# A change to a kernel

A Trainium2 kernel in raw Bass. Each change is traced through the code before it is run; then its result is given, and at the end why.

## The inputs

From the reference program:

~~~python
D_MODEL = 1024
BATCH = 1
SEQ = 256
DEPTH = 2
CTX_LEN = 256
GRID_W = 64
N_MOD = 9
D_FF = 2816
FFN_RES = 0.5
POOL_WIDTH = 256
POOL_WINDOWS = (2, 4, 8, 16)
POOL_GROUP = POOL_WIDTH // 4
DN_HEADS = 4
DN_DK = 64
DN_DV = 64
DN_CONV = 5
DN_CHUNK = 64
DN_QK = DN_HEADS * DN_DK
DN_VW = DN_HEADS * DN_DV
DN_CONV_CH = 2 * DN_QK + DN_VW
ATT_HEADS = 8
ATT_KV = 2
ATT_GROUP = ATT_HEADS // ATT_KV
ATT_HD = 64
ATT_BLOCK = 128
ROPE_BASE = 10000.0
N_BRANCH = 3
MIX_WIDTH = POOL_WIDTH + DN_VW + ATT_HEADS * ATT_HD
IN_SPLITS = (POOL_WIDTH, DN_CONV_CH, DN_VW, 4 * DN_HEADS,
             ATT_HEADS * ATT_HD, ATT_KV * ATT_HD, ATT_KV * ATT_HD, N_BRANCH * D_MODEL)
IN_COLS = POOL_WIDTH + DN_CONV_CH + DN_VW + 4 * DN_HEADS + ATT_HEADS * ATT_HD + 2 * ATT_KV * ATT_HD + N_BRANCH * D_MODEL
kernel_name = "hybrid_pool_deltanet_gqa_prefix_dit"
F32 = jnp.float32
_drawn_inputs = setup_inputs
def setup_inputs(seed: int = 0) -> dict:
    key = jax.random.key(seed)
    ks = iter(jax.random.split(key, 40))
    D = D_MODEL
    nrm = lambda shape, scale: jax.random.normal(next(ks), shape, F32) * scale
    gain = lambda shape: 1.0 + nrm(shape, 0.02)
    a_log = jnp.log(jax.random.uniform(next(ks), (DEPTH, 2, DN_HEADS), F32, 1.0, 16.0))
    dt = jnp.exp(jax.random.uniform(next(ks), (DEPTH, 2, DN_HEADS), F32, np.log(1e-3), np.log(1e-1)))
    dt_bias = dt + jnp.log(-jnp.expm1(-dt))
    w_branch = jnp.concatenate([nrm((DEPTH, POOL_WIDTH, D), POOL_WIDTH ** -0.5),
                                nrm((DEPTH, DN_VW, D), DN_VW ** -0.5),
                                nrm((DEPTH, ATT_HEADS * ATT_HD, D), (ATT_HEADS * ATT_HD) ** -0.5)], axis=1)
    return {
        "x": nrm((BATCH, SEQ, D), 1.0),
        "c": nrm((BATCH, D), 1.0),
        "ctx": nrm((BATCH, CTX_LEN, D), 1.0),
        "c_ctx": nrm((D,), 1.0),
        "w_ada": nrm((DEPTH, D, N_MOD * D), 0.5 * D ** -0.5),
        "b_ada": nrm((DEPTH, N_MOD * D), 0.02),
        "norm_ffn1": gain((DEPTH, D)),
        "w_ffn1_in": nrm((DEPTH, D, 2 * D_FF), D ** -0.5),
        "w_ffn1_out": nrm((DEPTH, D_FF, D), D_FF ** -0.5),
        "norm_mix": gain((DEPTH, D)),
        "w_in": nrm((DEPTH, D, IN_COLS), D ** -0.5),
        "pool_w": nrm((DEPTH, 4, POOL_GROUP, POOL_GROUP), POOL_GROUP ** -0.5),
        "pool_scale": gain((DEPTH, POOL_WIDTH)),
        "dn_conv": nrm((DEPTH, DN_CONV, DN_CONV_CH), DN_CONV ** -0.5),
        "dn_a_log": a_log,
        "dn_dt_bias": dt_bias,
        "dn_norm": gain((DEPTH, DN_DV)),
        "q_norm": gain((DEPTH, ATT_HD)),
        "k_norm": gain((DEPTH, ATT_HD)),
        "w_branch": w_branch,
        "w_out": nrm((DEPTH, D, D), D ** -0.5),
        "norm_ffn2": gain((DEPTH, D)),
        "w_ffn2_in": nrm((DEPTH, D, 2 * D_FF), D ** -0.5),
        "w_ffn2_out": nrm((DEPTH, D_FF, D), D_FF ** -0.5),
        "norm_final": gain((D,)),
    }
def setup_inputs(seed=0):
    import zlib
    import numpy as np
    out = dict(_drawn_inputs(seed))
    spreads = {}
    factors = {'norm_ffn1': 8.0,
     'norm_mix': 8.0,
     'pool_scale': 8.0,
     'dn_norm': 8.0,
     'q_norm': 8.0,
     'k_norm': 8.0,
     'norm_ffn2': 8.0,
     'norm_final': 2.794}
    for name, (base, spread) in spreads.items():
        noise = np.random.default_rng([zlib.crc32(name.encode()), seed]).standard_normal(out[name].shape)
        drawn = base * np.exp(spread * noise) if base else spread * noise
        out[name] = __import__('jax').numpy.asarray(drawn.astype(out[name].dtype))
    for name, factor in factors.items():
        out[name] = (out[name] * factor).astype(out[name].dtype)
    return out
~~~

## The kernel

This version passes the check below. Parts that the changes do not touch are left out, as marked.

~~~python
from contextlib import ExitStack
import numpy as np
import concourse.bass as bass
from concourse import mybir
F32 = mybir.dt.float32
F32R = mybir.dt.float32r
ACT = mybir.ActivationFunctionType
ALU = mybir.AluOpType
AXX = mybir.AxisListType.X
P = 128
D = 1024
KD = D // P
LAT, CTX = 256, 256
TOK = LAT + CTX
TT = TOK // P
DEPTH = 2
FF = 2816
KF = FF // P
GRID_W = 64
WINDOWS = (2, 4, 8, 16)
HEADS = 4
HD = 64
QH = 8
TAPS = 5
EPS = 1e-6
N_MOD = 9
ADA = N_MOD * KD
OFF_POOL, OFF_QKV, OFF_Z, OFF_BA, OFF_AQ, OFF_AK, OFF_AV, OFF_GATE = 0, 256, 1024, 1280, 1296, 1808, 1936, 2064
CHUNKS = ((0, 6), (6, 12), (12, 17), (17, 22))
N_FFN = 2 * KF + 4 * KD
N_PROJ = 16
N_MIX = N_PROJ + 4 * KD + KD
FFN_BASE = (0, N_FFN + N_MIX, 2 * N_FFN + N_MIX, 3 * N_FFN + 2 * N_MIX)
MIX_BASE = (N_FFN, 3 * N_FFN + N_MIX)
FFN_STAGE = (0, 2, 3, 5)
# ... lines 36 to 41 stand in the diff
ADA_FIRST = 2 * KD
ADA_REST = DEPTH * ADA - ADA_FIRST
ADA_ROUNDS = (KF + KD - 2, KF + 1, KF // 2 + 2)
ADA_BASE = (0, KF + KD - 2, 2 * KF + KD - 1)
assert 2 * sum(ADA_ROUNDS) == ADA_REST
V_ADA, V_N1, V_NM, V_N2, V_PS, V_CONV, V_DN, V_QN, V_KN = 0, 72, 80, 88, 96, 98, 128, 129, 130
N_VEC = 131
LEVELS = (16, 32, 64)
SUB = LEVELS[0]
QUAD = 2 * SUB
PREP_UNITS = ((6, 6), (5, 6))
SPREAD, PACKED = 5, 2
NAT = (4 * QH, 2 * QH)
N_GATE = 3 * KD
GATE_BLOCK, BRANCH_BLOCK = N_PROJ, N_PROJ + N_GATE
SUM_POINTS, NORM_POINTS, LAST_POINTS = 3, 9, 2
LAST_UNITS = (4, 6)
Y_ORDER = (0, 1, 4, 5, 6, 7, 2, 3)
Y_EARLY = 6
POOL_POINTS = (4, 2)
QKV_TILES = (2, 3, 4, 5, 0, 1)
PREP_POINTS = 4
SCAN_UNITS = ((1, 2, 0, 2, 0, 2, 0), (2, 3, 2, 3, 0, 3, 0))
SCAN_POINTS = len(SCAN_UNITS[0])
DELTA_POINTS = PREP_POINTS + 1 + SCAN_POINTS
NORM_ORDER = (4, 5, 6, 7, 8, 0, 1, 2, 3)
def gate_plan(l):
    units = [KD] * SUM_POINTS + [2] * NORM_POINTS + [2] * POOL_POINTS[l] + [(1, 2)[l]] * NAT[l]
    rest = N_GATE * KD - sum(units) - sum(LAST_UNITS) - 2 * sum(SCAN_UNITS[l])
    for w in range(2):
        n = rest * (w + 1) // 2 - rest * w // 2
        units += [PREP_UNITS[l][w]] * PREP_POINTS + [n - PREP_UNITS[l][w] * PREP_POINTS] + list(SCAN_UNITS[l])
    units += LAST_UNITS
    return [sum(units[:i]) for i in range(len(units) + 1)]
def gates_finished(l, p):
    if p < 0 or p + 1 >= len(gate_plan(l)):
        return range(0)
    return range(gate_plan(l)[p] // KD, gate_plan(l)[p + 1] // KD)
def pool_point(l, i):
    return SUM_POINTS + NORM_POINTS + i
def head_point(l, n):
    return pool_point(l, POOL_POINTS[l]) + n
def delta_point(l, w, i):
    return head_point(l, NAT[l]) + w * DELTA_POINTS + i
C_ID, C_SWAP, C_HEADS = 0, 128, 256
N_KEEP = 384
C_TRI, C_LV = N_KEEP, N_KEEP + 256
C_COS = C_LV + len(LEVELS) * 2 * 64
C_SIN = C_COS + LAT
C_MIN = C_SIN + LAT
C_LOW = C_MIN + 2 * P
C_HALF = C_LOW + SUB * SUB
N_CONST = N_KEEP + 2 * D
C_IDR = C_HALF + 8
assert C_IDR + P <= N_CONST
NEVER = -2.0 ** 100
def build_program(nc, a):
    with ExitStack() as ctx:
        def sb(name, shape, dt=F32, at=ctx):
            return at.enter_context(nc.sbuf_tensor(name, shape, dt))
        def sem(name):
            return ctx.enter_context(nc.semaphore(name))
        class Signal:
            def __init__(self, name, *per_layer):
                self.sem = sem(name)
                self.before = [sum(per_layer[:i]) for i in range(len(per_layer))]
            def at(self, layer, n):
                return self.before[layer] + n
        ones = sb("ones", [P, P])
        eps_col = sb("eps_col", [P, 1])
        one_col = sb("one_col", [P, 1])
        vecs = sb("vecs", [P, DEPTH, N_VEC])
        nfin = sb("nfin", [P, KD])
        c_in = sb("c_in", [P, KD, 2])
        c_act = sb("c_act", [P, KD, 2])
        ada_sum = sb("ada_sum", [P, 4])
        scale_first = sb("scale_first", [P, KD, 2])
        sb("pad_rows", [P, 8])
# ... lines 120 to 127 stand in the diff
        w_hi = sb("w_hi", [P, RING, KD * P], F32R)
        ada = sb("ada", [P, 2, KD * P])
        buf_a = sb("buf_a", [P, 2, TOK])
        buf_b = sb("buf_b", [P, 2, TOK])
        rms = sb("rms", [P, TOK])
        inv = sb("inv", [P, TOK])
        consts = sb("consts", [P, N_KEEP])
        with ExitStack() as s:
            c_wide = sb("c_wide", [P, 2, D], at=s)
        with ExitStack() as s:
            masks_r = sb("masks_r", [P, N_CONST - N_KEEP], F32R, at=s)
        ident_r = masks_r[:, C_IDR - N_KEEP:C_IDR - N_KEEP + P]
        masks = sb("masks", [P, N_CONST - N_KEEP])
        gate_sums = nc.dram_tensor("gate_sums", (DEPTH, N_GATE, P, TOK), F32, kind="Internal")
        mod_rest = sb("mod_rest", [P, ADA_REST // 2, 4])
        mod = sb("mod", [P, DEPTH, ADA, 2])
        gain = sb("gain", [P, DEPTH, 3, KD, 2])
        ident = consts[:, C_ID:C_ID + P]
        swap = consts[:, C_SWAP:C_SWAP + P]
        head_ones = consts[:, C_HEADS:C_HEADS + P]
        cos = masks[:, C_COS - N_KEEP:C_COS - N_KEEP + LAT]
        sin = masks[:, C_SIN - N_KEEP:C_SIN - N_KEEP + LAT]
        def tri(d):
            return masks[:, d * P:(d + 1) * P]
        low_mask = masks[:, C_LOW - N_KEEP:C_HALF - N_KEEP]
        def side_rows(z):
            return masks[:, C_HALF - N_KEEP + 2 + z:C_HALF - N_KEEP + 3 + z]
        def minus_rows(h, r):
            return masks[r, C_HALF - N_KEEP + 4 + h:C_HALF - N_KEEP + 5 + h]
        def half_rows(h, r):
            return masks[r, C_HALF - N_KEEP + 2 + h:C_HALF - N_KEEP + 3 + h]
        def mask_never(d):
            return masks_r[:, C_MIN - N_KEEP + d * P:C_MIN - N_KEEP + (d + 1) * P].rearrange(
                "p (o n) -> p o n", o=1).to_broadcast([P, 4, P])
        def mask_level(i):
            return masks[:, C_LV - N_KEEP + i * P:C_LV - N_KEEP + (i + 1) * P].rearrange(
                "p (z o n) -> p z o n", z=2, o=1).to_broadcast([P, 2, 4, 64])
        with ExitStack() as s:
            ada_first = sb("ada_first", [P, ADA_FIRST, KD * P], at=s)
# ... lines 167 to 174 stand in the diff
        qkvT = sb("qkvT", [P, 6, TOK], at=mixer)
        s = ExitStack()
        pre = sb("pre", [P, 2, 2, LAT + 4], at=s)
        conv = sb("conv", [P, 2, TOK], at=s)
        kT = sb("kT", [P, TOK], at=s)
        v_nat = sb("v_nat", [P, TT, P], at=s)
        pool_nat = sb("pool_nat", [P, TT, 2 * P], at=s)
        pool_mats = sb("pool_mats", [P, 2, 4, LAT], at=s)
        pooled = sb("pooled", [P, 2, 2, LAT], at=s)
        prob = sb("prob", [P, 2, TOK], at=s)
        probT = sb("probT", [P, 2, TOK], at=s)
        w_pool = sb("w_pool", [P, 2, HD], at=s)
        ba_rowsT = sb("ba_rowsT", [P, TOK], at=s)
        sb("pad_ba", [P, 2416], at=s)
        ba_raw = sb("ba_raw", [P, KD * P], at=s)
        ba_hi = sb("ba_hi", [P, KD * P], F32R, at=s)
        ba_lo = sb("ba_lo", [P, KD * P], F32R, at=s)
        s.close()
        s = ExitStack()
        k_nat = sb("k_nat", [P, TT, 2 * P], at=s)
        amT = sb("amT", [P, 16, P], at=s)
        tm = sb("tm", [P, 16, P], at=s)
        qkm = sb("qkm", [P, 16, P], at=s)
        q_dec = sb("q_dec", [P, 2, TOK], at=s)
        em = sb("em", [P, 2, 4, P], at=s)
        eg = sb("eg", [P, 2, 4, P], at=s)
        wT = sb("wT", [P, 2, TT, P], at=s)
        state = sb("state", [P, 2, 2, HD], at=s)
        vnew = sb("vnew", [P, 2, 2, HD], at=s)
        ba = sb("ba", [P, TT, 16], at=s)
        ba_rows = sb("ba_rows", [P, 16], at=s)
        beta = sb("beta", [P, TT, 8], at=s)
        beta_minus = sb("beta_minus", [P, TT, 8], at=s)
        gdt = sb("gdt", [P, TT, 8], at=s)
        g_abs = sb("g_abs", [P, TT, 8], at=s)
        g_log = sb("g_log", [P, TT, 8], at=s)
        neg_a = sb("neg_a", [P, 8], at=s)
        g_cum = sb("g_cum", [P, 2, TT, 4], at=s)
        g_exp = sb("g_exp", [P, 2, TT, 4], at=s)
        g_end = sb("g_end", [P, 2, TT, 4], at=s)
        g_state = sb("g_state", [P, 2, 2, TT], at=s)
        stat = sb("stat", [P, 2, 4], at=s)
        g_minus = sb("g_minus", [P, 2, TT, 4], at=s)
        sb("pad", [P, 104], at=s)
        um = sb("um", [P, 16, P], at=s)
        xm = sb("xm", [P, 16, HD], at=s)
        vd_nat = sb("vd_nat", [P, TT, 2 * P], at=s)
        y = sb("y", [P, KD, TOK], at=s)
        s.close()
        oT = qkvT[:, 4:6, :]
        ke = xm
        sub = xm[:, :, :].rearrange("p q n -> p (q n)")
        sub_pack, sub_sum, sub_t, sub_raw = sub[:, 0:512], sub[:, 0:256], sub[:, 256:512], sub[:, 512:1024]
        sub_part, sub_back = sub_raw, sub_raw
        quads = [slice(q * QUAD, (q + 1) * QUAD) for q in range(P // QUAD)]
        def packed(h, q):
            r = quads[q]
            out = []
            for e in range(2):
                c = q * QUAD + e * SUB
                to = sub_pack[r, :].rearrange("p (i z t e) -> p e z t i", z=2, t=8, e=2)[:, e, :, 4 * h:4 * h + 4, :]
                old = amT[r, 4 * h:4 * h + 4, c:c + SUB].rearrange("p (o t) n -> p o t n", o=1)
                out.append((to, old.to_broadcast([QUAD, 2, 4, SUB]), minus_rows(e, r)))
            return out
        def sub_halves(r0, rows, c0, cols, row_step=SUB, col_step=1):
            return bass.AP(xm, 2 * P + r0 * SUB + c0, [[8 * P, P], [(SUB + 1) * SUB // 2, 2], [row_step, rows], [col_step, cols]])
        def sub_terms(at, left):
            if left:
                return bass.AP(xm, at, [[8 * P, P], [SUB, SUB // 2], [0, SUB // 2], [1, SUB // 2]])
            return bass.AP(xm, at, [[8 * P, P], [0, SUB // 2], [1, SUB // 2], [SUB, SUB // 2]])
        def turned_back(q, h):
            r = quads[q]
            c = q * QUAD + h * SUB
            return (tm[r, :, c:c + SUB], sub_back[r, :].rearrange("p (x t h) -> p t x h", t=16, h=2)[:, :, :, h],
                    half_rows(h, r))
        def t_mat(d, q):
            return tm[:, 8 * (1 - d) + q, :]
        def t_old(b, q, n):
            return bass.AP(tm, q * P + b, [[16 * P, P], [8 * P - b, 2], [2 * b, n * 64 // b], [1, b]])
        def t_bank(d, h):
# ... lines 255 to 266 left out
        ps = ctx.enter_context(nc.psum_tensor("ps", [P, 8, 512], F32))
# ... lines 268 to 272 left out
        s_raw = [sem(f"raw_loaded{i}") for i in range(RING)]
# ... lines 274 to 434 left out
        def proj_bank(n):
            return n if n < RING else n % 2
# ... lines 437 to 459 left out
        def _(sp):
# ... lines 461 to 470 left out
            def load(j, b, src, cols=KD * P, wait=True):
                if wait:
                    sp.wait_ge(s_pe, b - RING + 1)
                sp.dma_start(raw[:, j, 0:cols], src).then_inc(s_raw[j], 16)
            def ffn(f):
# ... lines 476 to 481 left out
                with sp.Fori(1 if f == 0 else 0, KF // 2) as it:
                    up(it)
                with sp.Fori(0, KD) as i:
                    for j, (k0, k1) in enumerate(CHUNKS):
                        load(j, b0 + 2 * KF + 4 * i + j, a["w_down"][f, i, :, k0 * P:k1 * P], (k1 - k0) * P)
            def mix(l):
# ... lines 488 to 499 left out
                for n in range(RING):
# ... lines 501 to 508 left out
                for n in range(RING, N_PROJ):
                    load(n % RING, b0 + n, a["w_proj"][l, n])
                for g in range(N_GATE + 4):
                    src = a["w_gate"][l, g] if g < N_GATE else a["w_merge"][l, g - N_GATE]
                    load(g % RING, b0 + GATE_BLOCK + g, src)
# ... lines 514 to 518 left out
                for m in range(4, 2 * KD):
                    src = a["w_merge"][l, m] if m < KD else a["w_out"][l, m - KD]
                    load(m % RING, b0 + BRANCH_BLOCK + m, src)
# ... lines 522 to 534 left out
        def _(pool):
# ... lines 536 to 632 left out
            with pool.Fori(1, KF) as r:
                load_ada(r)
            for k in range(KD):
                if k < KD - 2:
                    load_ada(KF + k)
# ... lines 638 to 652 left out
        def _(act):
# ... lines 654 to 669 left out
            def cast(j, cols=KD * P):
                return act.activation(w_hi[:, j % RING, 0:cols], raw[:, j, 0:cols], ACT.Copy)
            def landed(j, base, it=0):
                act.wait_ge(s_raw[j], 16 * (base // RING + 1) + 16 * it)
            def norm(s, l, which, n):
# ... lines 675 to 698 left out
                for k in range(KD):
# ... lines 700 to 707 left out
                    act.activation(h_hi[:, k, 0:n], buf_b[:, k % 2, 0:n], ACT.Copy).then_inc(s_hhi, 1)
                    if k == KD - 3 and s in FFN_STAGE:
                        casts(2, 4)
            def split_norm(s, l, which):
# ... lines 712 to 732 left out
                def upper(p, k):
                    c = part_cols(s, p, TOK)
                    act.wait_ge(s_act, shifted[k])
                    act.activation(h_hi[:, k, c], norm_slot(k)[:, c], ACT.Copy).then_inc(s_hhi, 1)
# ... lines 737 to 759 left out
            def ffn(f):
                n = n_tok(f)
                b0, p0 = FFN_BASE[f], f * KF
                def finish(q, j):
# ... lines 764 to 766 left out
                    def upper():
                        act.wait_ge(s_mul, p0 + q + 1)
                        act.activation(a_hi[:, q, 0:n], buf_b[:, j, 0:n], ACT.Copy).then_inc(s_ahi, 1)
                    return silu, upper
                def pair(q, j, it=0):
                    silu, upper = finish(q - 1, 1 - j)
                    silu()
                    for m in range(2):
                        landed(2 * (1 - j) + m, b0 + RING, it)
# ... lines 776 to 778 left out
                def down(i, j):
                    k0, k1 = CHUNKS[j]
                    landed(j, b0 + 2 * KF, i)
# ... lines 782 to 784 left out
                with act.Fori(0, KF // 2 - 1) as it:
                    pair(2 * it + 1, 1, it)
                    pair(2 * it + 2, 0, it)
                silu, upper = finish(KF - 2, 0)
# ... lines 789 to 792 left out
                silu, upper = finish(KF - 1, 1)
# ... lines 794 to 797 left out
                with act.Fori(1, KD) as i:
                    for j in range(RING):
                        down(i, j)
            def mixer_act(l):
# ... lines 802 to 831 left out
                def block(n):
                    landed(n % RING, b0 + n - n % RING)
                    cast(n % RING).then_inc(s_hi, 1)
# ... lines 835 to 862 left out
                def y_upper(j):
                    k = Y_ORDER[j]
                    act.activation(a_hi[:, KD + k, 0:no], y[:, k, 0:no], ACT.Copy).then_inc(yhi.sem, 1)
                for n in range(N_PROJ + 3):
                    if n >= RING:
# ... lines 868 to 1038 left out
                for i in range(KD):
# ... lines 1040 to 1043 left out
                    act.activation(a_hi[:, i, 0:no], buf_b[:, 0, 0:no], ACT.Copy).then_inc(mhi.sem, 1)
# ... lines 1045 to 1060 left out
        def _(vec):
# ... lines 1062 to 1098 left out
            def norm(s, n, final=False):
# ... lines 1100 to 1122 left out
                for k in range(KD):
# ... lines 1124 to 1126 left out
                    vec.tensor_tensor(h_lo[:, k, 0:n], buf_b[:, k % 2, 0:n], h_hi[:, k, 0:n].bitcast(F32),
# ... lines 1128 to 1130 left out
            def split_norm(s):
# ... lines 1132 to 1164 left out
                def rest(p, k):
                    c = part_cols(s, p, TOK)
                    vec.wait_ge(s_hhi, KD * part(s, p) + k + 1)
                    vec.tensor_tensor(h_lo[:, k, c], norm_slot(k)[:, c], h_hi[:, k, c].bitcast(F32),
# ... lines 1169 to 1202 left out
            def lower(j, b, cols=KD * P):
                vec.wait_ge(s_hi, b + 1)
                vec.tensor_tensor(w_lo[:, j % RING, 0:cols], raw[:, j, 0:cols],
                                  w_hi[:, j % RING, 0:cols].bitcast(F32), ALU.subtract).then_inc(s_lo, 1)
# ... lines 1207 to 1212 left out
            def ffn(f):
                n, l, which = n_tok(f), f // 2, 2 * (f % 2)
                b0, p0 = FFN_BASE[f], f * KF
# ... lines 1216 to 1220 left out
                def hidden_lower(q, j):
                    vec.wait_ge(s_ahi, p0 + q + 1)
                    vec.tensor_tensor(a_lo[:, q, 0:n], buf_b[:, j, 0:n], a_hi[:, q, 0:n].bitcast(F32),
# ... lines 1224 to 1246 left out
                bd = b0 + 2 * KF
# ... lines 1248 to 1253 left out
                with vec.Fori(0, KF // 2 - 1) as it:
# ... lines 1255 to 1257 left out
                multiply(KF - 2, 0)
                if f < 3:
                    r = r0 + (KF - 2 if f < 2 else KF // 2 - 1)
                    modulate(r, 0)
                    modulate(r, 1)
                hidden_lower(KF - 2, 0)
                down(0, 1)
                multiply(KF - 1, 1)
                hidden_lower(KF - 1, 1)
                if f == 0:
                    modulations(0, 2, 3)
                if f < 2:
                    modulate(r0 + KF - 1, 0)
                    modulate(r0 + KF - 1, 1)
                down(0, 2)
                down(0, 3)
                if f == 0:
                    modulate(KF, 0)
                    modulate(KF, 1)
# ... lines 1277 to 1288 left out
                turn(0, 1, KF + 1 if f == 0 else ADA_BASE[1] + KF if f == 1 else ADA_BASE[2] + KF // 2 if f == 2 else None)
                with vec.Fori(1, KD // 2 - 1) as it:
                    turn(it, 0, KF + 2 * it if f == 0 else None)
                    turn(it, 1, KF + 2 * it + 1 if f == 0 else None)
                turn(KD // 2 - 1, 0, ADA_BASE[2] + KF // 2 + 1 if f == 2 else None)
# ... lines 1294 to 1299 left out
            def mixer_vec(l):
# ... lines 1301 to 1322 left out
                def gates(p):
                    for g in gates_finished(l, p - 1):
                        lower((g + 3) % RING, b0 + GATE_BLOCK + g + 3)
                for n in range(N_PROJ + 3):
                    if n >= RING:
                        lower(n % RING, b0 + n)
# ... lines 1329 to 1508 left out
                def y_lower(j):
                    k = Y_ORDER[j]
                    vec.wait_ge(yhi.sem, yhi.at(l, j + 1))
                    vec.tensor_tensor(a_lo[:, KD + k, 0:no], y[:, k, 0:no], a_hi[:, KD + k, 0:no].bitcast(F32),
                                      ALU.subtract).then_inc(ylo.sem, 1)
                for w in range(2):
# ... lines 1515 to 1528 left out
                    for i, b in enumerate(LEVELS):
# ... lines 1530 to 1539 left out
                        for n in late[i:i + 1]:
                            lower(n % RING, b0 + n)
# ... lines 1542 to 1607 left out
                for i in range(KD):
# ... lines 1609 to 1614 left out
                    lower((i + 3) % RING, bm + i + 3)
                    vec.wait_ge(mhi.sem, mhi.at(l, i + 1))
                    vec.tensor_tensor(a_lo[:, i, 0:no], buf_b[:, 0, 0:no], a_hi[:, i, 0:no].bitcast(F32),
                                      ALU.subtract).then_inc(mlo.sem, 1)
                bo = bm + KD
                for i in range(KD if l else SPLIT_OUT):
                    vec.wait_ge(s_pe, bo + i + 1)
                    add_to_x(i, 7 * i if i < 2 else 4 + i % 2, no, l, 1).then_inc(outd.sem, 1)
                    if i + 3 < KD:
                        lower((i + 3) % RING, bo + i + 3)
# ... lines 1625 to 1652 left out
        def _(pe):
# ... lines 1654 to 1717 left out
            def products(out, rows_hi, rows_lo, j, k, i, n, first, last):
                wh, wl = w_hi[:, j % RING, k * P:(k + 1) * P], w_lo[:, j % RING, k * P:(k + 1) * P]
                c = n if isinstance(n, slice) else slice(0, n)
                pe.matmul(out, wh, rows_hi[:, i, c], start=first, stop=False)
                pe.matmul(out, wh, rows_lo[:, i, c], start=False, stop=False)
                return pe.matmul(out, wl, rows_hi[:, i, c], start=False, stop=last)
            def dense(j, b, bank, n, hi=h_hi, lo=h_lo, at=0):
# ... lines 1725 to 1728 left out
            def first_four(s, b):
                lag = 3
                for p in range(2):
                    c = part_cols(s, p, TOK)
                    def product(m, k):
                        return products(ps[:, m, c], h_hi, h_lo, m, k, k, c, k == 0, k == KD - 1)
# ... lines 1735 to 1751 left out
                    for m in range(2, RING):
# ... lines 1753 to 1758 left out
                            ins.then_inc(s_pe, 1)
            def first_two(s, b, n):
                pe.wait_ge(s_lo, b + 2)
                for k in range(KD):
                    pe.wait_ge(s_h, KD * part(s) + k + 1)
                    for m in range(2):
                        ins = products(ps[:, m, 0:n], h_hi, h_lo, m, k, k, n, k == 0, k == KD - 1)
                        if k == KD - 1:
                            ins.then_inc(s_pe, 1)
            def ffn(f):
                n, s = n_tok(f), FFN_STAGE[f]
                b0, p0 = FFN_BASE[f], f * KF
                def up(q, j):
                    for m in range(2):
                        dense(2 * j + m, b0 + 2 * q + m, 2 * j + m, n).then_inc(s_pe, 1)
                if NORM_PARTS[s] == 2:
                    first_four(s, b0)
                else:
                    first_two(s, b0, n)
                    up(1, 1)
                with pe.Fori(1, KF // 2) as it:
                    for j in range(2):
                        pe.wait_ge(s_mul, p0 + 2 * it + j - 1)
                        up(2 * it + j, j)
                def down(it, j):
                    i = 2 * it + j
                    if not (f == 0 and isinstance(it, int)):
                        pe.wait_ge(s_down, KD * f + i - 1)
                    for m, (k0, k1) in enumerate(CHUNKS):
                        if isinstance(it, int) and i == 0:
                            pe.wait_ge(s_alo, p0 + k1)
                        pe.wait_ge(s_lo, b0 + 2 * KF + 4 * i + m + 1)
                        for k in range(k0, k1):
                            ins = products(ps[:, 4 + j, 0:n], a_hi, a_lo, m, k - k0, k, n, k == 0, k == KF - 1)
                        ins.then_inc(s_pe, 1)
                down(0, 0)
                down(0, 1)
                if f == 3:
                    with pe.Fori(1, KD // 2) as it:
                        down(it, 0)
                        down(it, 1)
                    return
                with pe.Fori(1, KD // 2 - 1) as it:
                    down(it, 0)
                    down(it, 1)
                i, s = KD - 1, (1, 3, 4)[f]
                bd = b0 + 2 * KF + 4 * i
                pe.wait_ge(s_down, KD * f + i - 2)
                for m, (k0, k1) in enumerate(CHUNKS):
                    pe.wait_ge(s_lo, bd - 4 + m + 1)
                    for k in range(k0, k1):
                        ins = products(ps[:, 4, :], a_hi, a_lo, m, k - k0, k, TOK, k == 0, k == KF - 1)
                    ins.then_inc(s_pe, 1)
                pe.wait_ge(s_down, KD * f + i - 1)
                c = part_cols(s, 0, TOK)
                for m, (k0, k1) in enumerate(CHUNKS):
                    pe.wait_ge(s_lo, bd + m + 1)
                    for k in range(k0, k1):
                        ins = products(ps[:, 5, c], a_hi, a_lo, m, k - k0, k, c, k == 0, k == KF - 1)
                ins.then_inc(s_half, 1)
                pe.wait_ge(s_down, KD * f + i)
                c = part_cols(s, 1, TOK)
                for m, (k0, k1) in enumerate(CHUNKS):
                    for k in range(k0, k1):
                        ins = products(ps[:, 4, c], a_hi, a_lo, m, k - k0, k, c, k == 0, k == KF - 1)
                        if k == 3:
                            part_sums(s, 0)
                        if k == 8:
                            part_spread(s, 0)
                    ins.then_inc(s_pe, 1)
            def mixer_pe(l):
                b0, no = MIX_BASE[l], (TOK, LAT)[l]
                first_four(MIX_STAGE[l], b0)
                def head_sum(i, n, bank):
                    pe.wait_ge(hsq.sem, hsq.at(l, i + 1))
                    for t in range(n // P):
                        c = root_cols(l, i) + 2 * t
                        ins = pe.matmul(ps[:, bank, c:c + 2], buf_a[:, i % 2, t * P:(t + 1) * P],
                                        head_ones[:, 0:P:HD], start=True, stop=True)
                    ins.then_inc(hsum.sem, 1)
# ... lines 1839 to 1847 stand in the diff
                    tok = conv_tok(l, n) if n < 6 else TOK if n < 8 else no
                    dense(n, b0 + n, proj_bank(n), tok).then_inc(s_pe, 1)
                    if 9 <= n < 12:
                        m = n - 2
                        pe.wait_ge(evac.sem, evac.at(l, m + 1))
                        for t in range((TOK if m == 7 else no) // P):
                            ins = pe.transpose(ps[:, m - 5, t * P:(t + 1) * P],
                                               channel_rows(m)[:, t * P:(t + 1) * P], ident)
                        ins.then_inc(tkt.sem, 1)
                    if n == 6:
                        pe.wait_ge(bat.sem, bat.at(l, 1))
                        for t in range(TT):
                            ins = pe.transpose(ps[:, 6, t * 16:(t + 1) * 16], ba_rowsT[0:16, t * P:(t + 1) * P],
                                               ident[0:16, 0:16])
                        ins.then_inc(bax.sem, 1)
                    if n >= 9:
                        head_sum(n - 9, norm_tok(l, n - 9), 5)
                def gates(p):
                    plan = gate_plan(l)
                    for c in range(plan[p], plan[p + 1]):
                        g, k = divmod(c, KD)
                        b = b0 + GATE_BLOCK + g
                        if k == 0:
                            pe.wait_ge(s_lo, b + 1)
                            if g >= 2:
                                pe.wait_ge(gev.sem, gev.at(l, g - 1))
                            else:
                                pe.wait_ge(bae.sem, bae.at(l, 1))
                        ins = products(ps[:, 6 + g % 2, 0:no], h_hi, h_lo, g, k, k, no, k == 0, k == KD - 1)
                        if k == KD - 1:
                            ins.then_inc(s_pe, 1)
                def spread(i, j, n):
                    if 4 <= j < 9:
                        pe.wait_ge(hn.sem, hn.at(l, j - 3))
                    for t in range(n // P):
                        c = root_cols(l, i) + 2 * t
                        for e in range(2):
                            ins = pe.matmul(ps[e * HD:(e + 1) * HD, spread_bank(j), t * P:(t + 1) * P],
                                            inv[:, c + e:c + e + 1].to_broadcast([P, HD]), ident, start=True, stop=True)
                    ins.then_inc(hbc.sem, 1)
                def rotate(i):
                    pe.wait_ge(hn.sem, hn.at(l, i - 3))
                    if i >= 6:
                        pe.wait_ge(rop.sem, rop.at(l, i - 5))
                    src = kT[:, 0:LAT] if i == 4 else y[:, i - 1, 0:LAT]
                    pe.matmul(ps[:, 2 + i % 2, 0:LAT], swap, src, start=True, stop=True).then_inc(swp.sem, 1)
                pe.wait_ge(s_mask, 16 * (l + 1))
                gates(0)
                head_sum(7, no, 5)
                gates(1)
                head_sum(8, no, 5)
                gates(2)
                pe.wait_ge(evac.sem, evac.at(l, N_PROJ))
                pe.wait_ge(tke.sem, tke.at(l, 3))
                pe.wait_ge(hin.sem, hin.at(l, 1))
                for j, i in enumerate(NORM_ORDER):
                    spread(i, j, norm_tok(l, i))
                    if 1 <= j <= 5:
                        rotate(NORM_ORDER[j - 1])
                    gates(SUM_POINTS + j)
                pe.wait_ge(s_pm, 32 * (l + 1))
                pe.wait_ge(hn.sem, hn.at(l, 8))
                for s in range(no // LAT):
                    if s:
                        pe.wait_ge(pl2.sem, pl2.at(l, s))
                    for g in range(4):
                        r = slice((g % 2) * HD, (g % 2 + 1) * HD)
                        for kt in range(2):
                            ins = pe.matmul(ps[r, 4, (g // 2) * LAT:(g // 2 + 1) * LAT],
                                            pool_nat[:, 2 * s + kt, g * HD:(g + 1) * HD], pool_mats[:, kt, g, :],
                                            start=(kt == 0), stop=(kt == 1))
                    ins.then_inc(pl1.sem, 1)
                    gates(pool_point(l, 2 * s))
                    pe.wait_ge(pl2.sem, pl2.at(l, s + 1))
                    if s:
                        pe.wait_ge(pl4.sem, pl4.at(l, s))
                    for g in range(4):
                        r = slice((g % 2) * HD, (g % 2 + 1) * HD)
                        ins = pe.matmul(ps[r, 5, (g // 2) * LAT:(g // 2 + 1) * LAT], w_pool[r, g // 2, :],
                                        pooled[r, s, g // 2, :], start=True, stop=True)
# ... lines 1928 to 2117 left out
                def branch(i, k0, k1):
                    bank = 3 * (i % 2) + (0 if k0 < 2 else 1 if k0 < 4 else 2)
                    for k in range(k0, k1):
                        ins = products(ps[:, bank, 0:no], a_hi, a_lo, i, k, KD + k, no, k == k0, k == k1 - 1)
# ... lines 2122 to 2145 left out
                for i in range(2):
                    pe.wait_ge(s_lo, bo + i + 1)
                    for k in range(KD - 1):
                        products(ps[:, 7 * i, 0:no], a_hi, a_lo, i, k, k, no, k == 0, False)
                pe.wait_ge(mlo.sem, mlo.at(l, KD))
                for i in range(2):
                    products(ps[:, 7 * i, 0:no], a_hi, a_lo, i, KD - 1, KD - 1, no, False, True).then_inc(s_pe, 1)
                for i in range(2, KD if l else SPLIT_OUT):
                    pe.wait_ge(outd.sem, outd.at(l, i - 1))
                    dense(i, bo + i, 4 + i % 2, no, a_hi, a_lo).then_inc(s_pe, 1)
                if l:
                    return
                for p in range(2):
                    c = part_cols(2, p, TOK)
                    for i in range(SPLIT_OUT, KD):
# ... lines 2161 to 2166 left out
                        for k in range(KD):
                            ins = products(ps[:, out_bank(i, p), c], a_hi, a_lo, i, k, k, c, k == 0, k == KD - 1)
# ... lines 2169 to 2223 left out
def lay_out(v):
# ... lines 2225 to 2236 left out
    for l in range(DEPTH):
        for n in ("1", "2"):
            u = blocks(v[f"w_ffn{n}_in"][l])
            ups.append(np.stack([u[:KF], u[KF:]], 1).reshape(2 * KF, P, KD * P))
# ... lines 2241 to 2282 left out
~~~

## The check

Each version is built for the chip and then run in the instruction-level simulator with its race detector on. The run must end, and the outputs must be finite and agree with the reference within bounds. A version can fail by a data race, a semaphore race, a deadlock, NaN or inf, wrong values, a read of memory that it has not written, or a refusal by the build. The simulator fills memory that was never written with NaN and refuses most reads of bytes that still belong to an earlier tile. The race detector takes semaphore waits and drains, with what follows from them, as order. Queue order serves between TensorE's matmuls and transposes, except in the row-tile case below; on another engine it does not order a compute instruction's write after an earlier compute instruction's read, whatever the distance. It also counts as data races, when nothing orders them, two engines on one PSUM bank and 32-partition quadrant, reads included; two matmuls from different row tiles of one tiling mode into one bank and quadrant; and two Pool instructions in which different Q7 cores both read or both write the same 16 partitions, the cores being counted from each operand's start partition. A wait on an engine's compute instruction covers its earlier compute instructions. Most reads of SBUF or PSUM bytes last written under another tensor's name are refused, padding included.

## Change 1, to the kernel above

~~~diff
--- before.py
+++ after.py
@@ -36,6 +36,7 @@
 MIX_STAGE = (1, 4)
 STAGE_BASE = (FFN_BASE[0], MIX_BASE[0], FFN_BASE[1], FFN_BASE[2], MIX_BASE[1], FFN_BASE[3])
 RING = 4
+H_GAP, A_GAP = 16, 4
 SPLIT_STAGES = (1, 2, 3, 4)
 NORM_PARTS = (1, 2, 2, 2, 2, 1, 1)
 SPLIT_OUT = 5
@@ -120,8 +121,8 @@
         x = sb("x", [P, KD, TOK])
         with ExitStack() as s:
             gate_in = sb("gate_in", [P, 4, 3, TOK], at=s)
-        h_hi = sb("h_hi", [P, KD, TOK], F32R)
-        h_lo = sb("h_lo", [P, KD, TOK], F32R)
+        h_hi = sb("h_hi", [P, KD, TOK + H_GAP], F32R)
+        h_lo = sb("h_lo", [P, KD, TOK + H_GAP], F32R)
         with ExitStack() as s:
             raw = sb("raw", [P, RING, KD * P], at=s)
         w_lo = sb("w_lo", [P, RING, KD * P], F32R)
@@ -167,8 +168,8 @@
             ada_rows = sb("ada_rows", [P, 2, TOK], at=s)
             first_sq = sb("first_sq", [P, KD, TOK], at=s)
         with ExitStack() as s:
-            a_hi = sb("a_hi", [P, KF, TOK], F32R, at=s)
-            a_lo = sb("a_lo", [P, KF, TOK], F32R, at=s)
+            a_hi = sb("a_hi", [P, KF, TOK + A_GAP], F32R, at=s)
+            a_lo = sb("a_lo", [P, KF, TOK + A_GAP], F32R, at=s)
         with ExitStack() as s:
             out_t = sb("out_t", [P, KD, LAT], at=s)
         mixer = ctx.enter_context(ExitStack())
@@ -1839,9 +1840,9 @@
                 pe.wait_ge(bal.sem, bal.at(l, 1))
                 for k in range(KD):
                     wh, wl = ba_hi[:, k * P:(k + 1) * P], ba_lo[:, k * P:(k + 1) * P]
-                    pe.matmul(ps[:, 6, :], wh, h_hi[:, k, :], start=(k == 0), stop=False)
-                    pe.matmul(ps[:, 6, :], wh, h_lo[:, k, :], start=False, stop=False)
-                    ins = pe.matmul(ps[:, 6, :], wl, h_hi[:, k, :], start=False, stop=(k == KD - 1))
+                    pe.matmul(ps[:, 6, :], wh, h_hi[:, k, 0:TOK], start=(k == 0), stop=False)
+                    pe.matmul(ps[:, 6, :], wh, h_lo[:, k, 0:TOK], start=False, stop=False)
+                    ins = pe.matmul(ps[:, 6, :], wl, h_hi[:, k, 0:TOK], start=False, stop=(k == KD - 1))
                 ins.then_inc(bap.sem, 1)
                 for n in range(RING, N_PROJ):
                     pe.wait_ge(evac.sem, evac.at(l, n - 1))
~~~

### Trace

1. The diff, hunk by hunk.
- Constants: `H_GAP, A_GAP = 16, 4`.
- `h_hi`, `h_lo`: rows grow from 512 to 528 floats, 8 rows each. Each tensor goes from 16384 to 16896 bytes per partition. `gate_in` aliases them.
- `a_hi`, `a_lo`: rows grow from 512 to 516 floats, 22 rows each, from 45056 to 45408 bytes each. They lie in a closed scope that `ada_first` and the mixer buffers share.
- `mixer_pe`, the `ba` product: `h_hi[:, k, :]` and `h_lo[:, k, :]` become `0:TOK`. The output is bank 6, 512 columns.

2. Is each operand legal and inside its tensor? `ps[:, 6, :]` has 512 columns and the moving operand is now 0:512, which match. With the old full slice the operand would have been 528 wide, so that edit is needed. `products` slices with `c = n if isinstance(n, slice) else slice(0, n)`, so every dense product keeps its width. The norm, the casts and the subtractions use `0:n`, `0:no` or `c`. No printed access names columns 512 and up, so no pad word is read. Some users of these tensors are in left-out lines.

3. Is there space? Everything outside the shared scope, before the change: small tensors through `pad_rows` about 1920 (with rounding), `x` 16384, `h_hi`+`h_lo` 32768, `w_lo` (over `raw`) 16384, `w_hi` 16384, `ada` 8192, `buf_a`+`buf_b` 8192, `rms`+`inv` 4096, `consts` 1536, `masks` 8192, `mod_rest` 1024, `mod` 1152, `gain` 384. The sum is 116608. The shared scope is the maximum of several layouts, formed next.

4. Offsets in the shared scope, from its base. `qkvT` 0..12288. Second group: `k_nat` 12288..16384, `amT` 16384..24576, `tm` 24576..32768, `qkm` 32768..40960, `q_dec` ..45056, `em` ..49152, `eg` ..53248, `wT` ..57344, `state`+`vnew` ..59392. The small tensors with `pad` take 2016 bytes, to 61408. Then `um` 61408..69600, `xm` ..73696, `vd_nat` ..77792, `y` 77792..94176. The first group ends at 73728 with `ba_lo`. The FFN pair ends at 90112 before and 90816 after. The maximum stays 94176. The total is 210784 before and 211808 after, against about 208 KiB. The Trainium skill's SBUF page gives about 208 KiB usable, so about 1,000 bytes remain and the sum fits.

5. `gate_in` over `h`. Slots are 6144 bytes. Before, slot 0 covered `h_hi` rows 0..2 exactly. Now rows start every 2112 bytes: slot 1 (6144..12288) also touches the tail of row 2 (4224..6272), slot 2 (12288..18432) the tail of row 5, and slot 3 ends at 24576 inside `h_lo` row 3. Could a load now hit a live row? Each slot gains only an earlier row of the same sweep `k = 0..7`, and the last gate block reads the rows in that order. A release valid for the later row covers the earlier one, since TensorE completes in order. This closes; the load waits themselves are left out.

6. First FFN over `ada_first`, `ada_rows` (65536..69632) and `first_sq` (69632..86016). `a_lo` row 9 is now 63984..66032 and reaches `ada_rows`; row 11 is 68112..70160 and reaches `first_sq`. Before, rows 10 and 11 hit `ada_rows` exactly. `a_lo` row 9 follows the tenth product pair, while `h` must be complete before the first pair finishes. The squares feed the norm, and by their names the rows feed its modulation; both are thus consumed by then. The exact last reader is in left-out lines.

7. `a_lo` rows KD+k in the mixer, layer 0 (`no` = 512). Old row 15: 75776..77824. It already overlapped `y` row 0 by 32 bytes. New row 15 starts at 45408 + 15·2064 = 76368 and ends at 78416, so it overlaps `y` row 0 columns 0..155. Is `y` row 0 still needed? `Y_ORDER = (0, 1, 4, 5, 6, 7, 2, 3)`: row 0 is split at j = 0, row 7 (slot 15) at j = 5. `vec.wait_ge(yhi.sem, yhi.at(l, j + 1))` puts ScalarE's read of `y` row 0 before the write. VectorE's own read at j = 0 and its write at j = 5 already shared 32 bytes, so the needed order is the same for the same pair of instructions. Values: `y` row 0 has been split by then. Closed.

8. The other `a_lo` rows. Row 8 is 61920..63968 and row 9 63984..66032, both in `um`. Row 11 (68112..70160) spans `um` and `xm`; old row 11 ended at 69632 and spanned both too. Row 13 (72240..74288) spans `xm` and `vd_nat`; old row 13 ended at 73728 and spanned both. The set of tensor names met is unchanged, though sub-tiles move: rows 8 and 9 now reach `um` tile 9 by 16 bytes. Layer 1 writes 1024 bytes a row, row 15 ending at 77392, clear of `y`.

9. `a_hi` rows KD+k, layer 0. Before: rows 8..11 were `amT` exactly and 12..15 `tm` exactly. Now row 9 is 18576..20624 and reaches `amT` tile 8 by 144 bytes. Row 15 is 30960..33008 and runs 240 bytes into `qkm`, tile 0 columns 0..59. This is a new pair: ScalarE's write from `y_upper(5)` against readers of `qkm`. In layer 1 row 15 ends at 31984 and stays in `tm`.

10. Can that write meet a live `qkm`? `Y_EARLY = 6` puts j = 0..5 before the last two rows, and j = 5 is row 15. If these run inside the second scan, `qkm` may still be read. If they run after it, beside the closing norm of the delta output, `qkm` is dead. The companion split goes to `a_lo` rows 12..15, over `xm` (`ke = xm`) and `vd_nat`. By those names, scan operands are likely there, so the lower parts cannot precede the end of those reads. The upper parts could still be earlier. The waits before `y_upper` and the last readers of `qkm` are left out, so this remains possible and unproven.

11. Merge rows. `a_hi` rows 0..7 end at 16496, below row 8 at 16512; `a_lo` rows 0..7 end at 61904, below row 8 at 61920. Thus `branch` reading rows KD+k does not meet the writes of rows i. The mixer buffers below are dead once all of `y` exists.

12. FFN to mixer. Many first writers of mixer buffers follow projections, which TensorE issues after the last `down`. That `down` reads every `a_hi` and `a_lo` row, so the shifted row edges meet the same last reader. DMA loads of `ba_raw` (61440..65536) lie over rows of `a_lo` both before and after; their waits are left out.

13. Weighing. Widths, bounds and space close. The moved `y` overlap closes by `Y_ORDER` and an overlap already present. The riskiest new access is `a_hi` row 15 over `qkm` in layer 0. No printed line closes it fully; the companion `a_lo` rows over `ke` and `vd_nat` suggest that the splits come after the scan. If it fails, a data race on `qkm` would be met first. The printed lines show no fault, so the forecast is a pass with real doubt.

Verdict before the run: it passes the check (chance of passing: 64 in 100).

### Result

The version failed with a data race.

~~~text
RaceCondition: Single-core race (core 0)
READ(qkm) without proper synchronization with prior op WRITE(a_hi) which is Activation instruction #473, but this READ is only synchronized with Activation instructions through #469.
Prior Instruction I-2142 : ACT Activation out=[dt.float32r@a_hi_set+7740:[[11352, 128], [1, 512]]] in=[dt.float32@y_set+3584:[[4096, 128], [1, 512]], 0, 1, 0] func=ActivationFunctionType.Copy  update:S[y_hi_ready]++1
Current Instruction I-10076 :  PE Matmult out=[dt.float32@ps_set+2560:[[4096, 64], [1, 128]]] in=[dt.float32@qkm_set:[[2048, 128], [1, 128]], dt.float32@vnew_set:[[256, 128], [1, 64]]] start_tensor_calc=False stop_tensor_calc=True tile_size=(128, 64) tile_position=(0, 0) 
~~~

## Trying a fix

Steps 9 and 10 found this pair. ACT's #473 writes `a_hi` from element 7740, row 15 at byte 30960, from `y` at 3584, row 7. It ends at 33008, 240 bytes past `qkm`'s start. PE reads `qkm` tile 0 with `vnew`, covered through #469 only. `A_GAP` set it off. A repair can keep live bytes out of 32768..33008; a 256-byte pad after `tm` does.

~~~diff
--- before.py
+++ after.py
@@ -181,4 +181,5 @@
         v_nat = sb("v_nat", [P, TT, P], at=s)
         pool_nat = sb("pool_nat", [P, TT, 2 * P], at=s)
+        sb("pad_pool", [P, 64], at=s)
         pool_mats = sb("pool_mats", [P, 2, 4, LAT], at=s)
         pooled = sb("pooled", [P, 2, 2, LAT], at=s)
@@ -187,5 +188,5 @@
         w_pool = sb("w_pool", [P, 2, HD], at=s)
         ba_rowsT = sb("ba_rowsT", [P, TOK], at=s)
-        sb("pad_ba", [P, 2416], at=s)
+        sb("pad_ba", [P, 2352], at=s)
         ba_raw = sb("ba_raw", [P, KD * P], at=s)
         ba_hi = sb("ba_hi", [P, KD * P], F32R, at=s)
@@ -196,4 +197,5 @@
         amT = sb("amT", [P, 16, P], at=s)
         tm = sb("tm", [P, 16, P], at=s)
+        sb("pad_tm", [P, 64], at=s)
         qkm = sb("qkm", [P, 16, P], at=s)
         q_dec = sb("q_dec", [P, 2, TOK], at=s)
@@ -217,5 +219,5 @@
         stat = sb("stat", [P, 2, 4], at=s)
         g_minus = sb("g_minus", [P, 2, TT, 4], at=s)
-        sb("pad", [P, 104], at=s)
+        sb("pad", [P, 40], at=s)
         um = sb("um", [P, 16, P], at=s)
         xm = sb("xm", [P, 16, HD], at=s)
~~~

`qkm` moves to 33024, 16 bytes past row 15. The same pad before `pool_mats` keeps the later buffers of both groups aligned with each other. Shrinking `pad` and `pad_ba` by 256 bytes keeps `um` and `ba_raw` in place, so the total stays 211808. The new risk is shifted edges against FFN rows: `pool_mats` now touches `a_hi` row 18, in the same chunk as row 17. A second race over `gate_in` or the `a_lo` rows may still be hidden. Chance of passing: 73 in 100.

The patched version passed the check.

The run confirms that moving `qkm` behind a 64-word pad ends the race, with `A_GAP` and `H_GAP` kept; the patched version was not run on a chip. It cures the fault: the bytes no longer meet, no wait is added, and the space total is unchanged. It only moves 256 bytes of filler within each group. The `pool_mats`, `pad_ba` and `pad` hunks were not tested alone, so their need is not proven. Restoring `TOK` in `a_hi` would also part the pair, but would drop that part of the change.

## Why change 1 failed

The rule comes from the check: accesses by two engines to the same bytes, at least one of them a write, must be ordered by waits or drains, or by what follows from them. The Trainium skill's architecture page also calls unsynchronized concurrent access to the same memory a real hazard. `y_upper` has no wait in its body. Its calls and the `qkm` matmul stand in left-out lines, so that no other wait orders the two is known from the message. Before the change no wait was needed against `qkm`, because at 512 words a row, rows 8 to 15 ended exactly where `tm` ends. On a chip the write, if it came before that read, would put `y` values into a live scan operand (not run).

The trace in hindsight. Step 13 went wrong, after step 9 had found the exact 240 bytes and step 10 had rightly said that the upper parts "could still be earlier" than the lower ones. Step 13 let the `a_lo` rows over `ke` and `vd_nat` "suggest that the splits come after the scan" and forecast a pass. But `y_upper` does not wait for `y_lower`, so the place of the lower parts says nothing about it.

The printed code pointed the other way. `MIX_WIDTH` puts the pool in rows 0 and 1, the delta output in rows 2 and 3 and attention in rows 4 to 7. `Y_ORDER` leaves 2 and 3 to the end and `Y_EARLY = 6` sets the other six apart, which fits rows that need no scan result. Without a wait, a split beside the scan is safe only while the early rows share no byte with a buffer that the scan still uses. The patched version restores that.

Step 9 also missed that row 11 now ends at 24752, 176 bytes into `tm`; it is written last, at j = 7, as `y` row 3. The patched version keeps that overlap and passed. The space sums in steps 3 and 4 recount correctly.

To carry over. When the row pitch of a tensor that aliases others changes, recompute every row's end against its neighbours; where a row newly enters another tensor, look for waits that order the accesses to that row with the accesses to that tensor on the shared bytes, directly or through other waits. A wait that only holds back the writer's companion does not order the writer.
